# A change to a kernel

A Trainium2 kernel in raw Bass. Each change is traced through the code before it is run; then its result is given, and at the end why.

## The inputs

From the reference program:

~~~python
D_MODEL = 1024
BATCH = 1
SEQ = 256
DEPTH = 1
DEC_BATCH = 1
DEC_SEQ = 64
PAST_LEN = 256
CHUNK = 64
A_HEADS = 8
A_HEAD_DIM = 64
A_WIDTH = A_HEADS * A_HEAD_DIM
A_PAST_CHUNKS = 8
A_BAND = (A_PAST_CHUNKS + 1) * CHUNK
A_MAX_REL = 256
MLP_CHUNK = 128
MLP_GROUPS = 8
MLP_WIDTH = 512
MLP_GROUP_DIM = MLP_WIDTH // MLP_GROUPS
N_IN = 3 * A_WIDTH + 2 * MLP_WIDTH + 2 * D_MODEL
SPLIT_POINTS = (A_WIDTH, 2 * A_WIDTH, 3 * A_WIDTH, 3 * A_WIDTH + MLP_WIDTH,
                3 * A_WIDTH + 2 * MLP_WIDTH, 3 * A_WIDTH + 2 * MLP_WIDTH + D_MODEL)
N_EXPERTS = 64
TOP_K = 8
N_GROUPS = 8
TOPK_GROUPS = 4
EXPERT_DIM = 256
SHARED_DIM = 256
ROUTED_SCALE = 2.5
MOE_BLOCK = 256
PLE_DIM = 256
ALPHA = (2 * DEPTH) ** 0.25
BETA = (8 * DEPTH) ** -0.25
LN_EPS = 1e-5
kernel_name = 'streaming_hybrid_chunkattn_gmlp_moe_step'
~~~

The reference program's inputs, by name, type and shape:

~~~text
x_prompt: float32 [1, 256, 1024]
x_sample: float32 [1, 64, 1024]
cache_attn_k: float32 [1, 1, 256, 8, 64]
cache_attn_v: float32 [1, 1, 256, 8, 64]
p_prompt: float32 [1, 1, 256, 256]
p_sample: float32 [1, 1, 64, 256]
ln_in_g: float32 [1024]
ln_in_b: float32 [1024]
w_in: float32 [1, 1024, 4608]
attn_rel_bias: float32 [1, 8, 513]
mlp_ln_g: float32 [1, 512]
mlp_ln_b: float32 [1, 512]
mlp_w_s: float32 [1, 8, 128, 128]
mlp_b_s: float32 [1, 8, 128]
w_branch_a: float32 [1, 512, 1024]
w_branch_b: float32 [1, 512, 1024]
w_out: float32 [1, 1024, 1024]
ln1_g: float32 [1, 1024]
ln1_b: float32 [1, 1024]
router_w: float32 [1, 1024, 64]
router_bias: float32 [1, 64]
exp_w1: float32 [1, 64, 1024, 256]
exp_w3: float32 [1, 64, 1024, 256]
exp_w2: float32 [1, 64, 256, 1024]
shared_w1: float32 [1, 1024, 256]
shared_w3: float32 [1, 1024, 256]
shared_w2: float32 [1, 256, 1024]
ln2_g: float32 [1, 1024]
ln2_b: float32 [1, 1024]
ple_w_gate: float32 [1, 1024, 1024]
ple_w_proj: float32 [1, 256, 1024]
~~~

## The kernel

This version passes the check below. Parts that the changes do not touch are left out, as marked.

~~~python
from contextlib import ExitStack
import concourse.bass as bass
from concourse import mybir
F32 = mybir.dt.float32
F32R = mybir.dt.float32r
BF16 = mybir.dt.bfloat16
I32 = mybir.dt.int32
ALU = mybir.AluOpType
ACT = mybir.ActivationFunctionType
AX = mybir.AxisListType
ds = bass.ds
P = 128
ROWS = (128, 128, 64)
PAIRED = (128, 128, 128)
TOK = sum(ROWS)
HEADS, DH = 8, 64
EPS = 1e-5
ALPHA = 2.0 ** 0.25
SCALE = DH ** -0.5
ROUTED_SCALE = 2.5
MASKED = -1.0e30
def trunk_step(nc, x_prompt, x_sample, cache_k, cache_v, p_prompt, p_sample, ln_in_g, ln_in_b, w_in,
# ... lines 23 to 26 left out
    D = x_prompt.shape[2]
    KD = D // P
    N_IN = w_in.shape[2]
    CH = 256
    AW = HEADS * DH
    JW = AW // P
    NE = router_w.shape[2]
    HID = exp_w1.shape[3]
    GROUPS, PER_GROUP, KEEP_GROUPS = 8, NE // 8, 4
    SLOTS = 64
    PAIRS = NE // 2
    STEPS = PAIRS // 2
    MAX_ROUNDS = -(-TOK // SLOTS)
    TP = 3 * P
    REL = rel_bias.shape[2]
    PAD = 64
    PEXP = 2 * KD * HID + 2 * D
    Q0, K0, V0, U0, S0 = 0, 4, 8, 12, 16
    ZT = 28
    GATE_A = [V0 + j for j in range(4)] + [S0 + j for j in range(4)]
    GB0 = 20
    W_TILES = N_IN // P
    BRANCH_T = W_TILES
    OUT_T = BRANCH_T + KD
    SHARED_T = OUT_T + KD
    with ExitStack() as ctx:
        def sb(name, shape, dt=F32):
            return ctx.enter_context(nc.sbuf_tensor(name, shape, dt))
        def sem(name):
            return ctx.enter_context(nc.semaphore(name))
# ... lines 57 to 59 left out
        parts = sb("parts", [P, 2 * 3 * D], F32R)
# ... lines 61 to 63 left out
        split = sb("split", [P, 4, 2, 4 * P], F32R)
# ... lines 65 to 69 left out
        ident = sb("ident", [P, P])
# ... lines 71 to 83 left out
        lnincol = sb("lnincol", [P, 2, KD])
# ... lines 85 to 90 left out
        PS = ctx.enter_context(nc.psum_tensor("PS", [P, 8, 512], F32))
        def early(at, *shape, rows=P):
            n = 1
            for s in shape:
                n *= s
            v = ring[0:rows, at:at + n]
            if len(shape) == 2:
                return v.rearrange("p (a b) -> p a b", a=shape[0])
            if len(shape) == 3:
                return v.rearrange("p (a b c) -> p a b c", a=shape[0], b=shape[1])
            return v
# ... lines 102 to 117 left out
        lninrow = early(22016, P, rows=2 * KD)
# ... lines 119 to 123 left out
        yT = xs[:, :, :].rearrange("p t d -> p (t d)")[:, 0:KD * TOK].rearrange("p (k t) -> p k t", k=KD)
        outrows = PS[:, 0:6, :].rearrange("p (t b) s -> p t (b s)", t=3)
        def zv(at, n):
            return z[:, at:at + n]
# ... lines 128 to 152 left out
        gate_w = [ring[:, PEXP * e:PEXP * e + 4 * D].rearrange("p (k d) -> p k d", k=4) for e in range(2)]
# ... lines 154 to 162 left out
        GT = TOK + 2
# ... lines 164 to 168 left out
        def w13(pair, e, k):
            o = (2 * pair + e) * PEXP
            return ring[:, o:o + 2 * KD * HID].rearrange("p (m k h) -> p m k h", m=2, k=KD)[:, :, k, :]
        def w2(pair, e, k, half):
            o = (2 * pair + e) * PEXP + 2 * KD * HID + k * D + 512 * half
            return ring[:, o:o + 512]
        RW = PAD + REL
        rel_dram = nc.dram_tensor("rel_rows", (HEADS, RW), F32, kind="Internal")
        x_loaded = [sem(f"x_loaded{t}") for t in range(3)]
        lnin_loaded = sem("lnin_loaded")
        lnin_ps = sem("lnin_ps")
        lnin_turned = sem("lnin_turned")
        shift_ready = sem("shift_ready")
        rows_done = sem("rows_done")
        bank_free = sem("bank_free")
# ... lines 184 to 212 left out
        xT_ps = sem("xT_ps")
# ... lines 214 to 296 left out
        squared = sem("squared")
        var_ps = sem("var_ps")
        std2_ready = sem("std2_ready")
        offset_high = sem("offset_high")
        x2_high = sem("x2_high")
        x2_low = sem("x2_low")
        gate_scaled = sem("gate_scaled")
        yT_ready = sem("yT_ready")
        gate_high = sem("gate_high")
        gate_low = sem("gate_low")
        gate_used = sem("gate_used")
        gate_sig = sem("gate_sig")
        gate_rows = sem("gate_rows")
        y_ready = [sem(f"y_ready{t}") for t in range(3)]
        SHARED_BANK = (5, 6, 2, 3, 0, 1)
        PLE_BANK = (6, 7)
        MEAN_BANK, VAR_BANK = 5, 6
        GATE_BANK = (0, 1, 7, 0, 1, 7, 0, 1)
        GATE_GROUPS = ((0, 4), (4, 7), (7, 8))
        GATE_ORDER = [(t, h) for t in range(KD) for h in range(2)]
        SCAT_BANK = (2, 3, 7, 0, 1, 3, 7, 0)
        AHEAD = 5
        BRANCH_ORDER = (0, 2, 1, 3, 4, 6, 5, 7)
        CHUNK_STEPS = N_IN // CH // 2
        FIRST_STEPS = (S0 + JW) * P // CH // 2
        FIRST_T = 4 * FIRST_STEPS
        FIRST_HALVES = ((0, 0), (1, 0), (0, 1), (1, 1))
        GROUP_ORDER = (2, 0, 1)
        WL = 32
        block = ctx.enter_context(nc.Block())
        def cols(t):
            return slice(P * t, P * t + ROWS[t])
        def backwards(a, b):
            return slice(b - 1, a - 1 if a else None, -1)
        @block.sync
        def _(sp):
# ... lines 333 to 336 left out
            def load_chunk(c, first, second):
                sp.dma_start(wr[:, c, 0:4, :], first).then_inc(w_loaded[c], 16)
                sp.dma_start(wr[:, c, 4:KD, :], second).then_inc(w_loaded[c], 16)
# ... lines 340 to 343 left out
            def next_chunks(i):
                for c in range(2):
                    sp.wait_ge(w_low, 8 * i + 4 * c + 4)
                    n = ds((2 * i + c + 2) * CH, CH)
                    load_chunk(c, w_in_v[:, 0:4, n], w_in_v[:, 4:KD, n])
# ... lines 349 to 362 left out
            def up_loads(pair):
                n = KD * HID
                for e in range(2):
                    for m, wv in enumerate((w1_v, w3_v)):
                        o = (2 * pair + e) * PEXP + m * n
                        yield (ring[:, o:o + n], wv, e, w13_loaded[pair])
            def down_loads(pair):
                for e in range(2):
                    o = (2 * pair + e) * PEXP + 2 * KD * HID
                    yield (ring[:, o:o + 2 * D], w2_v, e, w2_loaded[pair])
            first = [(2 * j, x) for j in range(2) for x in up_loads(j)]
            first += [(2 * j, x) for j in range(2) for x in down_loads(j)]
            def first_expert_load(n=1):
                for _ in range(min(n, len(first))):
                    base, (dst, wv, e, s) = first.pop(0)
                    sp.dma_start(dst, wv[base + e]).then_inc(s, 16)
# ... lines 379 to 420 left out
            def expert_step(n, expert):
                for j in range(2):
                    sp.wait_ge(up_done[j], 2 * n)
                    for dst, wv, e, s in up_loads(j):
                        sp.dma_start(dst, wv[ds(expert + 2 * j + e, 1)].rearrange("o p n -> (o p) n")).then_inc(s, 16)
                for j in range(2):
                    sp.wait_ge(y_ps, 4 * n - 2 + 2 * j)
                    for dst, wv, e, s in down_loads(j):
                        sp.dma_start(dst, wv[ds(expert + 2 * j + e, 1)].rearrange("o p n -> (o p) n")).then_inc(s, 16)
# ... lines 430 to 435 left out
            for e in range(2):
                sp.dma_start(gate_w[e], gw_v[:, 4 * e:4 * e + 4, :]).then_inc(gate_loaded, 16)
            for g, (k0, k1) in enumerate(GATE_GROUPS):
                c = slice(P * k0, P * k1)
                for t in range(3):
                    sp.wait_ge(y_ready[t], g + 1)
                    out = y_prompt[0, P * t:P * (t + 1), c] if t < 2 else y_sample[0, :, c]
                    sp.dma_start(out, y_out[0:ROWS[t], t, c]).then_inc(y_stored, 16)
            sp.wait_ge(y_stored, 16 * 3 * len(GATE_GROUPS))
        @block.gpsimd
        def _(pool):
            pool.memset(ident[:, :], 0.0).then_inc(const_zero, 1)
            pool.memset(tri[:, :], 1.0).then_inc(const_zero, 1)
            pool.memset(onesb[:, :], 1.0)
# ... lines 450 to 456 left out
            pool.iota(round_thr[:, :], pattern=[[SLOTS, MAX_ROUNDS - 1]], base=SLOTS, channel_multiplier=0,
                      allow_small_or_imprecise_dtypes=True).then_inc(const_ready, 1)
            def low_half(raw, part, signal):
                part = part.rearrange("p h (k n) -> p h k n", k=4)
                pool.tensor_tensor(part[:, 1, :, :], raw, part[:, 0, :, :].bitcast(F32), ALU.subtract).then_inc(signal, 1)
            for n, (tile, half) in enumerate(FIRST_HALVES):
                pool.wait_ge(w_high, n + 1)
# ... lines 464 to 469 left out
            def toeplitz(dst, rows, par, keys, first):
                src = bass.AP(tensor=rel_dram, offset=par * RW + first - (rows - 1), ap=[[1, rows], [2 * RW, 4], [1, keys]])
                pool.dma_start(dst, src).then_inc(bias_loaded, 16)
            for par in range(2):
# ... lines 474 to 478 left out
                toeplitz(probs[:, 4 * par:4 * par + 4, :], DH, par, TOK, PAD)
            pool.wait_ge(lnin_turned, 1)
            pool.wait_ge(proj_free, 4 + 4)
            for t in range(3):
# ... lines 483 to 492 left out
            pool.wait_ge(weight_ready, 1)
            pool.tensor_tensor(probs, probs, srec[0:DH, 2, :].unsqueeze(2).to_broadcast([DH, HEADS, TOK]), ALU.mult).then_inc(prob_ready, 1)
            pool.wait_ge(weight_ready, 2)
            pool.tensor_tensor(prob0, prob0, srec[:, 1, :].unsqueeze(2).to_broadcast([P, HEADS, P]), ALU.mult).then_inc(prob_ready, 1)
            pool.wait_ge(ln_done, 3)
            pool.dma_start(new_mlp_prompt[0, 0], vn[:, 1, :]).then_inc(kv_stored, 16)
# ... lines 499 to 506 left out
            pool.wait_ge(router_high, 1)
            pool.tensor_tensor(rparts[:, 1, :, :], rw, rparts[:, 0, :, :].bitcast(F32), ALU.subtract).then_inc(router_low, 1)
            pool.wait_ge(w_low, 2 * SHARED_T + 4)
            for tile in range(2):
# ... lines 511 to 514 left out
            pool.tensor_tensor(xrows[:, 1, 0, :, :], xs[:, 0, :].rearrange("p (c k) -> p k c", k=KD),
                               xrows[:, 0, 0, :, :].bitcast(F32), ALU.subtract).then_inc(xrows_ready, 1)
            pool.memset(mean_w, 1.0 / D)
            pool.wait_ge(acc_scaled, 3)
            pool.wait_ge(shared_copied, KD)
            pool.wait_ge(pick_bf_ready, 3)
            pool.tensor_tensor(accT[:, 0:6, :], accT[:, 0:6, :], wr1[:, 0:6 * TOK].rearrange("p (k t) -> p k t", k=6), ALU.add)\
                .then_inc(shared_added, 1)
            for k in (6, 7):
                pool.tensor_tensor(accT[:, k, :], accT[:, k, :], sharedT[k], ALU.add).then_inc(shared_added, 1)
            for tile in range(2, KD):
                for half in range(2):
                    pool.wait_ge(gate_high, GATE_ORDER.index((tile, half)) + 1)
                    low_half(gate_w[half][:, :, P * tile:P * (tile + 1)], split[:, 2 * (tile % 2) + half, :, :], gate_low)
        @block.scalar
        def _(act):
            for i, v in enumerate((ln_in_g, ln_in_b)):
                act.dma_start(lninrow[KD * i:KD * (i + 1), :], v.rearrange("(k p) -> k p", k=KD)).then_inc(lnin_loaded, 16)
            act.dma_start(relpad[:, PAD:PAD + REL], rel_bias[0]).then_inc(rel_loaded, 16)
            def norm_std(n, preload=True):
                if preload:
                    nc.scalar.preload_act_table(ACT.Sqrt)
                act.wait_ge(var_ready, n)
                nc.scalar.activation(std[:, :], vareps[:, :], ACT.Sqrt).then_inc(std_ready, 1)
            def high(tile, half, load, reused, place=None):
                place = (tile if place is None else place) % 4
                act.wait_ge(w_loaded[place // 2], load)
                if reused:
                    act.wait_ge(half_used, 2 * (tile - 2) + half + 1)
                c = place // 2
                raw = wr[:, c, 4 * half:4 * half + 4, P * (place % 2):P * (place % 2) + P]
                nc.scalar.activation(split[:, 2 * (place % 2) + half, 0, :].rearrange("p (k n) -> p k n", k=4), raw, ACT.Copy)\
                    .then_inc(w_high, 1)
            nc.scalar.preload_act_table(ACT.Sqrt)
            def row_std(t):
                n = ROWS[t]
                act.wait_ge(var_ready, t + 1)
                nc.scalar.activation(std[0:n, t:t + 1], vareps[0:n, t:t + 1], ACT.Sqrt).then_inc(std_ready, 1)
            for t in range(2):
                row_std(t)
                act.wait_ge(shift_ready, t + 1)
                nc.scalar.activation(xs[:, t, :], xs[:, t, :], ACT.Identity, bias=shift[:, t:t + 1], scale=rstd[:, t:t + 1])\
                    .then_inc(rows_done, 1)
            def high_x(k):
                nc.scalar.activation(xT[:, 0, k, :], PS[:, k, 0:TOK], ACT.Identity, bias=lnincol[:, 1, k:k + 1], scale=lnincol[:, 0, k:k + 1])\
                    .then_inc(xT_high, 1)
            high(0, 0, WL, False)
            row_std(2)
            high(1, 0, WL, False)
            high(0, 1, WL, False)
            high(1, 1, WL, False)
            act.wait_ge(lnin_turned, 1)
            act.wait_ge(xT_ps, 3)
            for k in range(KD):
                if k == KD - 1:
                    act.wait_ge(bank_free, 1)
                high_x(k)
            def high_tile(ps_sem, ready, b, t):
                act.wait_ge(ps_sem, t + 1)
                src = PS[:, b:b + 2, :].rearrange("p b (k s) -> p (b k) s", k=4)[:, :, 0:ROWS[t]]
                nc.scalar.activation(xT[:, 0, :, cols(t)], src, ACT.Copy).then_inc(ready, 1)
# ... lines 576 to 586 left out
            def high_next(tile):
                for half in range(2):
                    high(tile + 2, half, WL * ((tile + 2) // 4 + 1), True)
# ... lines 590 to 620 left out
            def turned_probs(j):
                act.wait_ge(probT_ps, j + 1)
                b = 4 if j % 2 == 0 else 0
                nc.scalar.activation(probT[:, j, 0:2, :], PS[:, b:b + 2, 0:384], ACT.Copy).then_inc(probT_act, 1)
            def attention_high(j):
                act.wait_ge(oa_ps, j + 1)
                nc.scalar.activation(xT[:, 0, JW + j, :], PS[:, 7 if j % 2 == 0 else 3, 0:TOK], ACT.Copy).then_inc(oa_high, 1)
            turned_probs(0)
            nc.scalar.activation(zt[:, GB0:ZT, :], zt[:, GB0:ZT, :], ACT.Sigmoid).then_inc(sig_done, 1)
# ... lines 630 to 640 left out
            def high_m(i):
                act.wait_ge(half_used, 2 * BRANCH_T + (KD if i < 4 else 2 * KD))
                act.wait_ge(branch_free, 4 + i + 1)
                nc.scalar.activation(xT[:, 0, BRANCH_ORDER[i], :], mT[:, BRANCH_ORDER[i], :], ACT.Copy).then_inc(m_high, 1)
# ... lines 645 to 658 left out
            def embedding(k):
                act.wait_ge(ple_ps, k + 1)
                nc.scalar.activation(ple_early[k], PS[:, PLE_BANK[k % 2], 0:TOK], ACT.Copy).then_inc(ple_ready, 1)
# ... lines 662 to 697 left out
            def gathered(n, g):
                act.wait_ge(gather_ps, 4 * n + g + 1)
                nc.scalar.activation(xgT[:, 2 * g:2 * g + 2, :].rearrange("p k s -> p (k s)"), PS[:, g % 2, :], ACT.Copy)\
                    .then_inc(gathered_ready, 1)
# ... lines 702 to 710 left out
                def silu(j):
                    act.wait_ge(up_done[j], 2 * n + 2)
                    nc.scalar.activation(act_h[:, j, :], PS[:, 2 + j, 0:HID], ACT.Silu).then_inc(silu_done, 1)
                def hidden_T():
                    act.wait_ge(hidT_ps, n + 1)
                    nc.scalar.activation(hidT[:, :, :, :].rearrange("p a k s -> p (a k s)"), PS[:, 4, :], ACT.Copy)\
                        .then_inc(hidT_ready, 1)
                def hidden_T_of(j):
                    act.wait_ge(hidT_ps, n + j + 1)
                    nc.scalar.activation(hidT[:, j, :, :].rearrange("p k s -> p (k s)"), PS[:, 4, HID * j:HID * j + HID], ACT.Copy)\
                        .then_inc(hidT_ready, 1)
                def high(j, half):
                    act.wait_ge(y_ps, 4 * n + 2 * j + half + 1)
                    nc.scalar.activation(ysplit[:, j, 0, 512 * half:512 * half + 512], PS[:, 5 + half, :], ACT.Copy)\
                        .then_inc(y_high, 1)
# ... lines 726 to 746 left out
            def high_gate(tile, half, used=0):
                if used:
                    act.wait_ge(gate_used, used)
                nc.scalar.activation(split[:, 2 * (tile % 2) + half, 0, :].rearrange("p (k n) -> p k n", k=4),
                                     gate_w[half][:, :, P * tile:P * (tile + 1)], ACT.Copy).then_inc(gate_high, 1)
            act.wait_ge(gate_loaded, 32)
            act.wait_ge(scat_ps, (more + 1) * (KD * STEPS))
# ... lines 754 to 768 left out
            nc.scalar.preload_act_table(ACT.Sigmoid)
            def y_rows(g, t):
                act.wait_ge(gate_rows, 3 * g + t + 1)
                k0, k1 = GATE_GROUPS[g]
                nc.scalar.activation(y_out[0:ROWS[t], t, P * k0:P * k1], PS[0:ROWS[t], 2 + 3 * (g % 2) + t, 0:P * (k1 - k0)], ACT.Copy)\
                    .then_inc(y_ready[t], 1)
            for tile in range(KD):
                if 1 <= tile < KD - 2:
                    for half in range(2):
                        high_gate(tile + 2, half, 2 * tile + half + 1)
                act.wait_ge(gate_scaled, tile + 1)
                nc.scalar.activation(sgT[:, tile, 0:TOK], sgT[:, tile, 0:TOK], ACT.Sigmoid, bias=sgT[:, tile, TOK:TOK + 1]).then_inc(gate_sig, 1)
                for g in range(2):
                    if tile == GATE_GROUPS[g][1]:
                        for t in range(3 - g):
                            y_rows(g, t)
            for t in range(2):
                y_rows(2, t)
        @block.vector
        def _(dve):
            steps = {dve_step: 0, dve_last_step: 0}
            own = [dve_step]
            def step(ins):
                ins.then_inc(own[0], 1)
                steps[own[0]] += 1
                return steps[own[0]]
            def after(n):
                dve.wait_ge(own[0], n)
            def norm_statistics(x, width, rows_ready=None):
# ... lines 798 to 807 left out
                after(done)
                nc.vector.tensor_scalar(vareps[:, :], meanvar[:, :, 1], EPS, None, ALU.add).then_inc(var_ready, 1)
            def centre(x, vec, t, src=None):
                src = x if src is None else src
                return step(nc.vector.scalar_tensor_tensor(
                    out=x[0:ROWS[t], t, :], in0=src[0:ROWS[t], t, :], scalar=meanvar[0:ROWS[t], t, 0:1],
                    in1=vec[0:ROWS[t], 0, :], op0=ALU.subtract, op1=ALU.mult))
            def inverse_std(n):
                dve.wait_ge(std_ready, n)
                return step(nc.vector.reciprocal(rstd[:, :], std[:, :]))
            def scale(x, vec, t):
                nc.vector.scalar_tensor_tensor(
                    out=x[0:ROWS[t], t, :], in0=x[0:ROWS[t], t, :], scalar=rstd[0:ROWS[t], t:t + 1],
                    in1=vec[0:ROWS[t], 1, :], op0=ALU.mult, op1=ALU.add).then_inc(ln_done, 1)
            def norm(x, src, width, vec, loaded, n, rows_ready):
                norm_statistics(src, width, rows_ready)
# ... lines 824 to 834 left out
            def low(tile, half, place=None):
                place = (tile if place is None else place) % 4
                c = place // 2
                raw = wr[:, c, 4 * half:4 * half + 4, P * (place % 2):P * (place % 2) + P]
                parts = split[:, 2 * (place % 2) + half, :, :].rearrange("p h (k n) -> p h k n", k=4)
                dve.wait_ge(w_high, 2 * tile + half + 1)
                nc.vector.tensor_tensor(parts[:, 1, :, :], raw, parts[:, 0, :, :].bitcast(F32), ALU.subtract).then_inc(w_low, 1)
            def low_xT(high_sem, ready, bank):
                for t in range(3):
                    dve.wait_ge(high_sem, t + 1)
                    b = bank(t)
                    src = PS[:, b:b + 2, :].rearrange("p b (k s) -> p (b k) s", k=4)[:, :, 0:ROWS[t]]
                    nc.vector.tensor_tensor(xT[:, 1, :, cols(t)], src, xT[:, 0, :, cols(t)].bitcast(F32), ALU.subtract)\
                        .then_inc(ready, 1)
            after(step(nc.vector.memset(meanvar[:, :, :], 1.0)))
            def row_variance(t):
                n = ROWS[t]
                dve.wait_ge(x_loaded[t], 16)
                for h in range(2):
                    counted = step(nc.vector.bn_stats(stats[0:n, t, h, :], xs[0:n, t, 512 * h:512 * h + 512]))
                after(counted)
                after(step(nc.vector.bn_aggr(meanvar[0:n, t, :], stats[0:n, t, :, :].rearrange("p a b -> p (a b)"))))
                nc.vector.tensor_scalar(vareps[0:n, t:t + 1], meanvar[0:n, t, 1:2], EPS, None, ALU.add).then_inc(var_ready, 1)
            def row_inverse(t):
                n = ROWS[t]
                dve.wait_ge(std_ready, t + 1)
                after(step(nc.vector.reciprocal(rstd[0:n, t:t + 1], std[0:n, t:t + 1])))
            for t in range(2):
                row_variance(t)
                row_inverse(t)
                nc.vector.scalar_tensor_tensor(out=shift[:, t:t + 1], in0=meanvar[:, t, 0:1], scalar=-1.0, in1=rstd[:, t:t + 1],
                                               op0=ALU.mult, op1=ALU.mult).then_inc(shift_ready, 1)
            row_variance(2)
            dve.wait_ge(lnin_ps, 1)
            nc.vector.tensor_copy(lnincol[:, :, :].rearrange("p i k -> p (i k)"), PS[:, 7, 384:384 + 2 * KD]).then_inc(lnin_turned, 1)
            row_inverse(2)
            nc.vector.tensor_scalar(xs[0:ROWS[2], 2, :], xs[0:ROWS[2], 2, :], meanvar[0:ROWS[2], 2, 0:1], rstd[0:ROWS[2], 2:3],
                                    ALU.subtract, ALU.mult).then_inc(last_rows_done, 1)
            for k in range(KD):
                dve.wait_ge(xT_high, k + 1)
                after(step(nc.vector.tensor_scalar(yT[:, k, :], PS[:, k, 0:TOK], lnincol[:, 0, k:k + 1], lnincol[:, 1, k:k + 1],
                                                   ALU.mult, ALU.add)))
                nc.vector.tensor_tensor(xT[:, 1, k, :], yT[:, k, :], xT[:, 0, k, :].bitcast(F32), ALU.subtract).then_inc(xT_ready, 1)
            dve.wait_ge(w_low, 4)
            for half in range(2):
                low(2, half)
            for c in range(2):
                dve.wait_ge(prep_ps, c + 1)
                nc.vector.tensor_copy(ckT[:, :, P * c:P * (c + 1)], PS[:, 6 + c, :].rearrange("p (j s) -> p j s", j=4))\
                    .then_inc(prep_ready, 1)
            for tile in range(3, 6):
                for half in range(2):
                    low(tile, half)
# ... lines 888 to 894 left out
            def scores(pr, ps, t):
                nc.vector.scalar_tensor_tensor(out=pr, in0=ps, scalar=SCALE, in1=pr, op0=ALU.mult, op1=ALU.add)\
                    .then_inc(score_ready, 1)
# ... lines 898 to 904 left out
            def low_next(tile):
                for half in range(2):
                    low(tile + 2, half)
# ... lines 908 to 920 left out
            def maximum(place):
                t = GROUP_ORDER[place]
                pr, n = group[t]
                m = step(nc.vector.tensor_reduce(smax[0:n, t, :], pr, AX.X, ALU.max))
                after(m)
                nc.vector.tensor_scalar(snegmax[0:n, t, :], smax[0:n, t, :], -1.0, None, ALU.mult).then_inc(negmax_ready, 1)
            def divide(place):
                t = GROUP_ORDER[place]
                pr, n = group[t]
                dve.wait_ge(exp_done, place + 1)
                ins = nc.vector.reciprocal(srec[0:n, t, :], ssum[0:n, t, :])
                if t:
                    ins.then_inc(weight_ready, 1)
                    return
                after(step(ins))
                nc.vector.tensor_tensor(pr, pr, srec[0:n, t, :].unsqueeze(2).to_broadcast([n, HEADS, pr.shape[2]]), ALU.mult)\
                    .then_inc(prob_ready, 1)
# ... lines 938 to 958 left out
            def sample_probT(j):
                dve.wait_ge(probT_ps, j + 1)
                b = 6 if j % 2 == 0 else 2
                ps = PS[:, b, 0:384].rearrange("p (e k) -> p e k", e=2)
                dst = probT[:, j, 2, :].rearrange("p (e k) -> p e k", e=2)
                nc.vector.tensor_copy(dst[:, :, 0:128], ps[:, :, 0:128])
                nc.vector.tensor_copy(dst[0:DH, :, 128:192], ps[0:DH, :, 128:192]).then_inc(probT_dve, 1)
            def attention_out(j):
                dve.wait_ge(oa_high, j + 1)
                nc.vector.tensor_tensor(xT[:, 1, JW + j, :], PS[:, 7 if j % 2 == 0 else 3, 0:TOK], xT[:, 0, JW + j, :].bitcast(F32),
                                        ALU.subtract).then_inc(oa_ready, 1)
            sample_probT(0)
            dve.wait_ge(mix_ps, 1)
            dve.wait_ge(bs_loaded, 32)
            nc.vector.tensor_tensor(mixed[:, :, 0:2 * P].rearrange("p g (t s) -> p g t s", t=2),
                                    PS[:, 0:4, 0:2 * P].rearrange("p g (t s) -> p g t s", t=2),
                                    bs_rows.unsqueeze(2).to_broadcast([P, 4, 2, P]), ALU.add)
            nc.vector.tensor_tensor(mixed[:, :, 2 * P:TOK], PS[:, 0:4, 2 * P:TOK], bs_rows[:, :, 0:64], ALU.add).then_inc(mix_taken, 1)
            dve.wait_ge(gelu_u, 1)
            dve.wait_ge(mix_taken, 1)
# ... lines 979 to 989 left out
            def low_m(i):
                dve.wait_ge(m_high, i + 1)
                m = BRANCH_ORDER[i]
                nc.vector.tensor_tensor(xT[:, 1, m, :], mT[:, m, :], xT[:, 0, m, :].bitcast(F32), ALU.subtract).then_inc(m_low, 1)
# ... lines 994 to 1027 left out
            def stage(f):
                done = [step(f(t, ROWS[t])) for t in range(3)]
                after(done[-1])
# ... lines 1031 to 1062 left out
            def shared_hidden(m):
                dve.wait_ge(shared_silu, m + 1)
                dve.wait_ge(half_used, 2 * SHARED_T + 2 * m + 6)
                nc.vector.tensor_tensor(hsT[:, m, :], hsT[:, m, :], PS[:, 2 + m, 0:TOK], ALU.mult).then_inc(shared_hid, 1)
            shared_hidden(0)
            dve.wait_ge(pos_ps, 1)
# ... lines 1069 to 1079 left out
            def picks(expert, to, signal, rows=ROWS):
                for t in range(3):
                    k = rows[t]
                    nc.vector.tensor_tensor(
                        to[0:k, t, :].rearrange("p (e s) -> p e s", s=SLOTS),
                        iota_slot[0:k, :].unsqueeze(1).to_broadcast([k, 4, SLOTS]),
                        pos[0:k, t, ds(expert, 4)].unsqueeze(2).to_broadcast([k, 4, SLOTS]), ALU.is_equal).then_inc(signal, 1)
            def slot_values():
                for e in range(2):
                    h = slice(64 * e, 64 * e + 64)
                    ps = PS[h, 4, 0:20].rearrange("p (j f) -> p j f", j=2)
                    nc.vector.tensor_reduce(slots[h, :, 0], ps[:, :, 5 * e:5 * e + 3], AX.X, ALU.add).then_inc(slots_ready, 1)
                    nc.vector.tensor_reduce(slots[h, :, 1], ps[:, :, 5 * e + 3:5 * e + 5], AX.X, ALU.add).then_inc(slots_ready, 1)
            picks(0, pick, pick_ready, PAIRED)
            for t in range(1, 3):
                dve.wait_ge(xrows_high, t + 1)
                x = xs[0:ROWS[t], t, :].rearrange("p (c k) -> p k c", k=KD)
                low = xrows[0:P, 1, 1, :, :] if t == 1 else xrows[64:P, 0, 2, :, :]
                nc.vector.tensor_tensor(low, x, xrows[0:ROWS[t], 0, t, :, :].bitcast(F32), ALU.subtract).then_inc(xrows_ready, 1)
            for i in range(3):
                for at, k in ((0, NE), (NE, 4)):
# ... lines 1101 to 1112 left out
            def expert_step(n, expert, last=False):
# ... lines 1114 to 1118 left out
                for j in range(2):
                    dve.wait_ge(silu_done, 2 * n + j + 1)
                    nc.vector.scalar_tensor_tensor(out=hid[:, j, :], in0=PS[:, 2 + j, HID:2 * HID],
                                                   scalar=slots[:, j, 0:1], in1=act_h[:, j, :],
                                                   op0=ALU.mult, op1=ALU.mult).then_inc(hid_ready, 1)
                for j in range(2):
                    if j and not last:
# ... lines 1126 to 1128 left out
                    for half in range(2):
                        dve.wait_ge(y_high, 4 * n + 2 * j + half + 1)
                        c = slice(512 * half, 512 * half + 512)
                        nc.vector.tensor_tensor(ysplit[:, j, 1, c], PS[:, 5 + half, :], ysplit[:, j, 0, c].bitcast(F32),
                                                ALU.subtract).then_inc(y_low, 1)
                for q in range(KD):
                    dve.wait_ge(scat_ps, KD * n + q + 1)
                    nc.vector.tensor_tensor(accT[:, q, :], accT[:, q, :], PS[:, SCAT_BANK[q], 0:TOK], ALU.add)\
                        .then_inc(acc_last if last else acc_added, 1)
                if not last:
                    picks(expert, pick_bf, pick_bf_ready)
# ... lines 1140 to 1151 left out
                    dve.sem_inc(dve_rounds, 1)
                    with dve.Fori(0, STEPS) as i:
                        expert_step(r * STEPS + i + STEPS - 1, 4 * i + 4)
            expert_step(more * STEPS + STEPS - 1, None, last=True)
            own[0] = dve_last_step
            def low_gate(tile, half):
                parts = split[:, 2 * (tile % 2) + half, :, :].rearrange("p h (k n) -> p h k n", k=4)
                dve.wait_ge(gate_high, GATE_ORDER.index((tile, half)) + 1)
                nc.vector.tensor_tensor(parts[:, 1, :, :], gate_w[half][:, :, P * tile:P * (tile + 1)],
                                        parts[:, 0, :, :].bitcast(F32), ALU.subtract).then_inc(gate_low, 1)
            for tile in range(2):
                for half in range(2):
                    low_gate(tile, half)
            dve.wait_ge(offset_high, 1)
            nc.vector.tensor_tensor(gateT[:, 1, :, TOK:GT], ln2col[:, 1, :].unsqueeze(2).to_broadcast([P, KD, 2]),
                                    gateT[:, 0, :, TOK:GT].bitcast(F32), ALU.subtract)
            dve.wait_ge(mean_ps, 1)
            nc.vector.memset(rstdT[:, TOK:GT], 1.0)
            def low_x2(k):
                dve.wait_ge(x2_high, k + 1)
                nc.vector.scalar_tensor_tensor(out=gateT[:, 1, k, 0:TOK], in0=accT[:, k, :], scalar=ln2col[:, 0, k:k + 1],
                                               in1=gateT[:, 0, k, 0:TOK].bitcast(F32), op0=ALU.mult, op1=ALU.subtract).then_inc(x2_low, 1)
            for k in range(KD):
                nc.vector.tensor_tensor(accT[:, k, :], accT[:, k, :], PS[:, MEAN_BANK, 0:TOK], ALU.subtract).then_inc(centred_x2, 1)
                if k:
                    low_x2(k - 1)
            low_x2(KD - 1)
            dve.wait_ge(std2_ready, 1)
            after(step(nc.vector.reciprocal(rstdT[:, 0:TOK], stdT)))
            def scale_gate(tile):
                dve.wait_ge(gate_used, 2 * tile + 2)
                nc.vector.tensor_tensor(sgT[:, tile, :], PS[:, GATE_BANK[tile], 0:GT], rstdT, ALU.mult).then_inc(gate_scaled, 1)
            def scale_x2(k):
                return step(nc.vector.scalar_tensor_tensor(out=accT[:, k, :], in0=accT[:, k, :], scalar=ln2col[:, 0, k:k + 1], in1=rstdT[:, 0:TOK],
                                                           op0=ALU.mult, op1=ALU.mult))
            def sample_rows(g):
                t = 2
                dve.wait_ge(gate_rows, 3 * g + t + 1)
                k0, k1 = GATE_GROUPS[g]
                nc.vector.tensor_copy(y_out[0:ROWS[t], t, P * k0:P * k1], PS[0:ROWS[t], 2 + 3 * (g % 2) + t, 0:P * (k1 - k0)])\
                    .then_inc(y_ready[t], 1)
            dve.wait_ge(squared, KD)
            for tile in range(KD):
                scale_gate(tile)
                scaled = scale_x2(tile)
                dve.wait_ge(gate_sig, tile + 1)
                after(step(nc.vector.tensor_tensor(sgT[:, tile, 0:TOK], sgT[:, tile, 0:TOK], pleT[:, tile, :], ALU.mult)))
                after(scaled)
                nc.vector.scalar_tensor_tensor(out=sgT[:, tile, 0:TOK], in0=accT[:, tile, :], scalar=ln2col[:, 1, tile:tile + 1],
                                               in1=sgT[:, tile, 0:TOK], op0=ALU.add, op1=ALU.add).then_inc(yT_ready, 1)
            sample_rows(1)
            sample_rows(2)
        @block.tensor
        def _(pe):
            def transpose_rows(src, t, bank, signal):
                for k in range(KD):
                    ins = pe.transpose(PS[:, bank + k // 4, P * (k % 4):P * (k % 4) + ROWS[t]],
                                       src[0:ROWS[t], t, P * k:P * (k + 1)], ident[0:ROWS[t], 0:ROWS[t]])
                ins.then_inc(signal, 1)
            def fill(n, bank, at=0):
                for i in range(n):
                    ins = pe.matmul(PS[:, bank, at:at + P], ident[:, :], ident[:, :], start=True, stop=True)
                return ins
            pe.wait_ge(const_ready, 1)
            pe.wait_ge(var_ready, 1)
            fill(9, 6, 384)
            for t in range(3):
                if t == 2:
                    pe.wait_ge(lnin_loaded, 32)
                    pe.transpose(PS[:, 7, 384:384 + 2 * KD], lninrow, ident[0:2 * KD, 0:2 * KD]).then_inc(lnin_ps, 1)
                    pe.wait_ge(last_rows_done, 1)
                else:
                    pe.wait_ge(rows_done, t + 1)
                for k in range(KD):
                    ins = pe.transpose(PS[:, k, cols(t)], xs[0:ROWS[t], t, P * k:P * (k + 1)], ident[0:ROWS[t], 0:ROWS[t]])
                ins.then_inc(xT_ps, 1)
                if t < 2:
                    fill((2, 6)[t], 6, 384)
            fill(14, 7, 384).then_inc(bank_free, 1)
            def chunk_products(tile, k):
                if k % 4 == 0:
                    pe.wait_ge(w_low, FIRST_HALVES.index((tile, k // 4)) + 1)
                w = split[:, 2 * tile + k // 4, :, P * (k % 4):P * (k % 4 + 1)]
                for wp, xp in ((0, 0), (0, 1), (1, 0)):
                    ins = pe.matmul(PS[:, tile, 0:TOK], w[:, wp, :], xT[:, xp, k, :], start=(k == 0 and (wp, xp) == (0, 0)),
                                    stop=(k == KD - 1 and wp == 1))
                return ins
            for s in range(KD + 2):
# ... lines 1240 to 1253 left out
            def products(out, s, k0, start, stop, ready=None):
                for k in range(4):
                    if ready:
                        pe.wait_ge(ready, (1, 3, 3, 4, 5, 7, 7, 8)[k0 + k])
                    w = split[:, s, :, P * k:P * (k + 1)]
                    for wp, xp in ((0, 0), (0, 1), (1, 0)):
                        ins = pe.matmul(out, w[:, wp, :], xT[:, xp, k0 + k, :], start=(start and k == 0 and (wp, xp) == (0, 0)),
                                        stop=(stop and k == 3 and wp == 1))
                return ins
            def project(first, end, free, freed=0):
                with pe.Fori(first, end) as i:
                    for b in range(4):
                        pe.wait_ge(free, 4 * (i - first + freed) + b + 1)
                        for half in range(2):
                            pe.wait_ge(w_low, 2 * (4 * i + b) + half + 1)
                            products(PS[:, b, 0:TOK], 2 * (b % 2) + half, 4 * half, half == 0, half == 1).then_inc(half_used, 1)
            def tile_in(tile, bank):
                for half in range(2):
                    pe.wait_ge(w_low, 2 * tile + half + 1)
                    products(PS[:, bank, 0:TOK], 2 * (tile % 2) + half, 4 * half, half == 0, half == 1).then_inc(half_used, 1)
            def rows_of(first, t, bank):
                for j in range(JW):
                    ins = pe.transpose(PS[0:ROWS[t], bank, P * j:P * (j + 1)], zt[:, first + j, cols(t)], ident[:, :])
                ins.then_inc(tok_ps, 1)
            def query(h, t):
                return qback[64 * (h % 2):64 * (h % 2) + 64, h // 2, cols(t)]
            def head(tile, h, c):
                return zt[64 * (h % 2):64 * (h % 2) + 64, tile + h // 2, c]
# ... lines 1282 to 1398 left out
            def out_half(tile, half, ready=None):
                pe.wait_ge(w_low, 2 * (OUT_T + tile) + half + 1)
                return products(PS[:, tile % 4, 0:TOK], 2 * (tile % 2) + half, 4 * half, half == 0, half == 1, ready)
# ... lines 1402 to 1419 left out
            def embed(k):
                if k > 1:
                    pe.wait_ge(ple_ready, k - 1)
                for m in range(2):
                    ins = pe.matmul(PS[:, PLE_BANK[k % 2], 0:TOK], proj_w[:, m, P * k:P * (k + 1)], pT[:, m, :],
                                    start=(m == 0), stop=(m == 1))
                ins.then_inc(ple_ps, 1)
# ... lines 1427 to 1444 left out
            def shared_tile(b, halves=(0, 1)):
                for half in halves:
                    pe.wait_ge(w_low, 2 * (SHARED_T + b) + half + 1)
                    products(PS[:, b, 0:TOK], 2 * (b % 2) + half, 4 * half, half == 0, half == 1).then_inc(half_used, 1)
# ... lines 1449 to 1469 left out
            def gather(n, g):
                for k in range(2):
                    for part, t in ((0, 0), (1, 0), (0, 1), (1, 1), (0, 2)):
                        ins = pe.matmul(PS[:, g % 2, 256 * k:256 * k + 256], xrows[:, part, t, 2 * g + k, :],
                                        pick[:, t, :], start=(t == 0 and part == 0), stop=(t == 2))
                ins.then_inc(gather_ps, 1)
            def slot_table(expert):
                for j in range(2):
                    for t in range(3):
                        ins = pe.matmul(PS[:, 4, 10 * j:10 * j + 10], pick_bf[0:ROWS[t], t, P * j:P * (j + 1)],
                                        attrs[0:ROWS[t], t, ds(expert + 2 * j, 2), :].rearrange("p e f -> p (e f)"),
                                        start=(t == 0), stop=(t == 2))
                ins.then_inc(table_ps, 1)
            def shared_down(k):
                for m in range(2):
                    ins = pe.matmul(PS[:, SHARED_BANK[k % 6], 0:TOK], sw2[:, m, P * k:P * (k + 1)], hsT[:, m, :],
                                    start=(m == 0), stop=(m == 1))
                ins.then_inc(shared_ps, 1)
            further = []
            def expert_step(n, expert, first=False, last=False):
                def up(j, ks):
                    for k in ks:
                        if k == 0:
                            pe.wait_ge(w13_loaded[j], 64 * (n + 1))
                        for e in range(2):
                            c = slice(64 * e, 64 * e + 64)
                            ins = pe.matmul(PS[c, 2 + j, :], xgT[:, k, P * j + 64 * e:P * j + 64 * e + 64], w13(j, e, k),
                                            start=(k == 0), stop=(k == KD - 1))
                        if k % 4 == 3:
                            ins.then_inc(up_done[j], 1)
                def turn_hidden(pairs_of=(0, 1)):
                    pe.wait_ge(hid_ready, 2 * n + pairs_of[-1] + 1)
                    for j in pairs_of:
                        for k in range(2):
                            ins = pe.transpose(PS[:, 4, HID * j + P * k:HID * j + P * (k + 1)], hid[:, j, k::2], ident[:, :])
                    ins.then_inc(hidT_ps, 1)
                def down(j, half):
                    for k in range(2):
                        for e in range(2):
                            c = slice(64 * e, 64 * e + 64)
                            ins = pe.matmul(PS[c, 5 + half, :], hidT[:, j, k, c], w2(j, e, k, half), start=(k == 0), stop=(k == 1))
                    ins.then_inc(y_ps, 1)
                def gather_next(g):
                    if g >= 2:
                        pe.wait_ge(gathered_ready, 4 * n + g + 3)
                    gather(n + 1, g)
                def scatter(q, j):
                    if j == 0 and q >= AHEAD:
                        pe.wait_ge(*((acc_last, q - AHEAD + 2) if last else (acc_added, KD * n + q - AHEAD + 3)))
                    for part in range(2):
                        ins = pe.matmul(PS[:, SCAT_BANK[q], 0:TOK], ysplit[:, j, part, P * q:P * (q + 1)], scat[:, j, 0:TOK],
                                        start=(j == 0 and part == 0), stop=(j == 1 and part == 1))
                    if j == 1:
                        ins.then_inc(scat_ps, 1)
# ... lines 1524 to 1602 left out
            def gate_chunk(tile, k):
                w = split[:, 2 * (tile % 2) + k // 4, :, P * (k % 4):P * (k % 4 + 1)]
                for wp, xp in ((0, 0), (0, 1), (1, 0)):
                    ins = pe.matmul(PS[:, GATE_BANK[tile], 0:GT], w[:, wp, :], gateT[:, xp, k, :], start=(k == 0 and (wp, xp) == (0, 0)),
                                    stop=(k == KD - 1 and wp == 1))
                if k % 4 == 3:
                    ins.then_inc(gate_used, 1)
            def gate_turn(g):
                k0, k1 = GATE_GROUPS[g]
                pe.wait_ge(yT_ready, k1)
                if g == 2:
                    for t in range(3):
                        pe.wait_ge(y_ready[t], 1)
                for t in range(3):
                    for j in range(k0, k1):
                        ins = pe.transpose(PS[0:ROWS[t], 2 + 3 * (g % 2) + t, P * (j - k0):P * (j - k0 + 1)], sgT[:, j, cols(t)],
                                           ident[:, :])
                    ins.then_inc(gate_rows, 1)
            pe.wait_ge(gate_low, 4)
            fill(8, 7)
            for k in range(KD):
                pe.wait_ge(x2_low, k + 1)
                gate_chunk(0, k)
                pe.wait_ge(squared, k + 1)
                ins = pe.matmul(PS[:, VAR_BANK, 0:TOK], mean_w, squares[:, k, :], start=(k == 0), stop=(k == KD - 1))
            ins.then_inc(var_ps, 1)
            for tile in range(1, KD):
                if tile > 2:
                    pe.wait_ge(gate_scaled, tile - 2)
                for k in range(KD):
                    if k % 4 == 0:
                        pe.wait_ge(gate_low, GATE_ORDER.index((tile, k // 4)) + 1)
                    gate_chunk(tile, k)
                for g in range(2):
                    if tile == GATE_GROUPS[g][1]:
                        gate_turn(g)
            gate_turn(2)
_INS = ["x_prompt", "x_sample", "cache_attn_k", "cache_attn_v", "p_prompt", "p_sample", "ln_in_g", "ln_in_b", "w_in",
        "attn_rel_bias", "mlp_ln_g", "mlp_ln_b", "mlp_w_s", "mlp_b_s", "w_branch_a", "w_branch_b", "w_out", "ln1_g", "ln1_b",
        "router_w", "router_bias", "exp_w1", "exp_w3", "exp_w2", "shared_w1", "shared_w3", "shared_w2", "ln2_g", "ln2_b",
        "ple_w_gate", "ple_w_proj"]
def kernel(**inputs):
    import numpy as _np
    import concourse.bacc as _bacc
    from concourse import mybir as _mybir
# ... lines 1648 to 1655 left out
    for name in _INS:
        a = _np.ascontiguousarray(inputs[name])
        arrays[f"in_{name}_dram"] = a
        args.append(nc.dram_tensor(f"in_{name}_dram", a.shape, _mybir.dt.from_np(a.dtype), kind="ExternalInput").ap())
    for i, shape in enumerate(outs):
        args.append(nc.dram_tensor(f"out_{i}_dram", shape, _mybir.dt.float32, kind="ExternalOutput").ap())
# ... lines 1662 to 1665 left out
~~~

## The check

Each version is built for the chip and then run in the instruction-level simulator with its race detector on. The run must end, and the outputs must be finite and agree with the reference within bounds. A version can fail by a data race, a semaphore race, a deadlock, NaN or inf, wrong values, a read of memory that it has not written, or a refusal by the build. The simulator fills memory that was never written with NaN and refuses most reads of bytes that still belong to an earlier tile.

## Change 1, to the kernel above

~~~diff
--- before.py
+++ after.py
@@ -303,7 +303,7 @@
         gate_scaled = sem("gate_scaled")
         yT_ready = sem("yT_ready")
         gate_high = sem("gate_high")
-        gate_low = sem("gate_low")
+        gate_low = [sem(f"gate_low{h}") for h in range(2)]
         gate_used = sem("gate_used")
         gate_sig = sem("gate_sig")
         gate_rows = sem("gate_rows")
@@ -523,9 +523,8 @@
             for k in (6, 7):
                 pool.tensor_tensor(accT[:, k, :], accT[:, k, :], sharedT[k], ALU.add).then_inc(shared_added, 1)
             for tile in range(2, KD):
-                for half in range(2):
-                    pool.wait_ge(gate_high, GATE_ORDER.index((tile, half)) + 1)
-                    low_half(gate_w[half][:, :, P * tile:P * (tile + 1)], split[:, 2 * (tile % 2) + half, :, :], gate_low)
+                pool.wait_ge(gate_high, GATE_ORDER.index((tile, 0)) + 1)
+                low_half(gate_w[0][:, :, P * tile:P * (tile + 1)], split[:, 2 * (tile % 2), :, :], gate_low[0])
         @block.scalar
         def _(act):
             for i, v in enumerate((ln_in_g, ln_in_b)):
@@ -558,8 +557,8 @@
             def high_x(k):
                 nc.scalar.activation(xT[:, 0, k, :], PS[:, k, 0:TOK], ACT.Identity, bias=lnincol[:, 1, k:k + 1], scale=lnincol[:, 0, k:k + 1])\
                     .then_inc(xT_high, 1)
+            row_std(2)
             high(0, 0, WL, False)
-            row_std(2)
             high(1, 0, WL, False)
             high(0, 1, WL, False)
             high(1, 1, WL, False)
@@ -778,12 +777,12 @@
                         high_gate(tile + 2, half, 2 * tile + half + 1)
                 act.wait_ge(gate_scaled, tile + 1)
                 nc.scalar.activation(sgT[:, tile, 0:TOK], sgT[:, tile, 0:TOK], ACT.Sigmoid, bias=sgT[:, tile, TOK:TOK + 1]).then_inc(gate_sig, 1)
-                for g in range(2):
-                    if tile == GATE_GROUPS[g][1]:
-                        for t in range(3 - g):
-                            y_rows(g, t)
-            for t in range(2):
-                y_rows(2, t)
+                if tile == 5:
+                    for t in range(3):
+                        y_rows(0, t)
+            for g in range(1, 3):
+                for t in range(2):
+                    y_rows(g, t)
         @block.vector
         def _(dve):
             steps = {dve_step: 0, dve_last_step: 0}
@@ -864,17 +863,26 @@
                 row_inverse(t)
                 nc.vector.scalar_tensor_tensor(out=shift[:, t:t + 1], in0=meanvar[:, t, 0:1], scalar=-1.0, in1=rstd[:, t:t + 1],
                                                op0=ALU.mult, op1=ALU.mult).then_inc(shift_ready, 1)
-            row_variance(2)
             dve.wait_ge(lnin_ps, 1)
             nc.vector.tensor_copy(lnincol[:, :, :].rearrange("p i k -> p (i k)"), PS[:, 7, 384:384 + 2 * KD]).then_inc(lnin_turned, 1)
+            row_variance(2)
             row_inverse(2)
             nc.vector.tensor_scalar(xs[0:ROWS[2], 2, :], xs[0:ROWS[2], 2, :], meanvar[0:ROWS[2], 2, 0:1], rstd[0:ROWS[2], 2:3],
                                     ALU.subtract, ALU.mult).then_inc(last_rows_done, 1)
-            for k in range(KD):
+            def scaled_x(k):
                 dve.wait_ge(xT_high, k + 1)
-                after(step(nc.vector.tensor_scalar(yT[:, k, :], PS[:, k, 0:TOK], lnincol[:, 0, k:k + 1], lnincol[:, 1, k:k + 1],
-                                                   ALU.mult, ALU.add)))
+                return step(nc.vector.tensor_scalar(yT[:, k, :], PS[:, k, 0:TOK], lnincol[:, 0, k:k + 1], lnincol[:, 1, k:k + 1],
+                                                    ALU.mult, ALU.add))
+            def low_x(k, scaled):
+                after(scaled)
                 nc.vector.tensor_tensor(xT[:, 1, k, :], yT[:, k, :], xT[:, 0, k, :].bitcast(F32), ALU.subtract).then_inc(xT_ready, 1)
+            low_x(0, scaled_x(0))
+            scaled = scaled_x(1)
+            for k in range(1, KD):
+                this = scaled
+                if k < KD - 1:
+                    scaled = scaled_x(k + 1)
+                low_x(k, this)
             dve.wait_ge(w_low, 4)
             for half in range(2):
                 low(2, half)
@@ -1158,7 +1166,7 @@
                 parts = split[:, 2 * (tile % 2) + half, :, :].rearrange("p h (k n) -> p h k n", k=4)
                 dve.wait_ge(gate_high, GATE_ORDER.index((tile, half)) + 1)
                 nc.vector.tensor_tensor(parts[:, 1, :, :], gate_w[half][:, :, P * tile:P * (tile + 1)],
-                                        parts[:, 0, :, :].bitcast(F32), ALU.subtract).then_inc(gate_low, 1)
+                                        parts[:, 0, :, :].bitcast(F32), ALU.subtract).then_inc(gate_low[half if tile > 1 else 1], 1)
             for tile in range(2):
                 for half in range(2):
                     low_gate(tile, half)
@@ -1176,6 +1184,7 @@
                 if k:
                     low_x2(k - 1)
             low_x2(KD - 1)
+            low_gate(2, 1)
             dve.wait_ge(std2_ready, 1)
             after(step(nc.vector.reciprocal(rstdT[:, 0:TOK], stdT)))
             def scale_gate(tile):
@@ -1194,6 +1203,8 @@
             for tile in range(KD):
                 scale_gate(tile)
                 scaled = scale_x2(tile)
+                if 1 <= tile < KD - 2:
+                    low_gate(tile + 2, 1)
                 dve.wait_ge(gate_sig, tile + 1)
                 after(step(nc.vector.tensor_tensor(sgT[:, tile, 0:TOK], sgT[:, tile, 0:TOK], pleT[:, tile, :], ALU.mult)))
                 after(scaled)
@@ -1214,11 +1225,13 @@
                 return ins
             pe.wait_ge(const_ready, 1)
             pe.wait_ge(var_ready, 1)
-            fill(9, 6, 384)
+            fill(2, 6, 384)
+            pe.wait_ge(lnin_loaded, 32)
+            pe.transpose(PS[:, 7, 384:384 + 2 * KD], lninrow, ident[0:2 * KD, 0:2 * KD]).then_inc(lnin_ps, 1)
+            fill(4, 6, 384)
+            pe.wait_ge(lnin_turned, 1)
             for t in range(3):
                 if t == 2:
-                    pe.wait_ge(lnin_loaded, 32)
-                    pe.transpose(PS[:, 7, 384:384 + 2 * KD], lninrow, ident[0:2 * KD, 0:2 * KD]).then_inc(lnin_ps, 1)
                     pe.wait_ge(last_rows_done, 1)
                 else:
                     pe.wait_ge(rows_done, t + 1)
@@ -1226,8 +1239,8 @@
                     ins = pe.transpose(PS[:, k, cols(t)], xs[0:ROWS[t], t, P * k:P * (k + 1)], ident[0:ROWS[t], 0:ROWS[t]])
                 ins.then_inc(xT_ps, 1)
                 if t < 2:
-                    fill((2, 6)[t], 6, 384)
-            fill(14, 7, 384).then_inc(bank_free, 1)
+                    fill((1, 5)[t], 6, 384)
+            fill(8, 7, 384).then_inc(bank_free, 1)
             def chunk_products(tile, k):
                 if k % 4 == 0:
                     pe.wait_ge(w_low, FIRST_HALVES.index((tile, k // 4)) + 1)
@@ -1618,7 +1631,7 @@
                         ins = pe.transpose(PS[0:ROWS[t], 2 + 3 * (g % 2) + t, P * (j - k0):P * (j - k0 + 1)], sgT[:, j, cols(t)],
                                            ident[:, :])
                     ins.then_inc(gate_rows, 1)
-            pe.wait_ge(gate_low, 4)
+            pe.wait_ge(gate_low[1], 4)
             fill(8, 7)
             for k in range(KD):
                 pe.wait_ge(x2_low, k + 1)
@@ -1630,12 +1643,12 @@
                 if tile > 2:
                     pe.wait_ge(gate_scaled, tile - 2)
                 for k in range(KD):
-                    if k % 4 == 0:
-                        pe.wait_ge(gate_low, GATE_ORDER.index((tile, k // 4)) + 1)
+                    if k % 4 == 0 and tile > 1:
+                        pe.wait_ge(gate_low[k // 4], tile - 1 if k == 0 else tile + 3)
                     gate_chunk(tile, k)
-                for g in range(2):
-                    if tile == GATE_GROUPS[g][1]:
-                        gate_turn(g)
+                if tile == 5:
+                    gate_turn(0)
+            gate_turn(1)
             gate_turn(2)
 _INS = ["x_prompt", "x_sample", "cache_attn_k", "cache_attn_v", "p_prompt", "p_sample", "ln_in_g", "ln_in_b", "w_in",
         "attn_rel_bias", "mlp_ln_g", "mlp_ln_b", "mlp_w_s", "mlp_b_s", "w_branch_a", "w_branch_b", "w_out", "ln1_g", "ln1_b",
~~~

### Trace

1. The diff, hunk by hunk.
- `gate_low` becomes two semaphores.
- Pool's loop over gate tiles 2..7 keeps only half 0, on `gate_low[0]`.
- ACT: `row_std(2)` moves ahead of `high(0, 0, ...)`.
- ACT: `y_rows(0, t)` moves from tile 4 to tile 5; groups 1 and 2 follow the loop.
- DVE: the `lnincol` copy goes before `row_variance(2)`.
- DVE: the `yT`/`xT` low pass becomes a two-stage pipeline (`scaled_x`, `low_x`).
- DVE: `low_gate` signals `gate_low[1]`, and gains tile 2 half 1 and tiles 3..7 half 1.
- PE: the `lninrow` transpose moves ahead of the x transposes, followed by a wait on `lnin_turned`; `fill` counts shrink.
- PE: gate waits are rewritten; `gate_turn(0)` follows tile 5, `gate_turn(1)` follows the loop.

2. Counts on `gate_low`. Pool adds one per tile to `gate_low[0]`: tile 2 gives 1, tile 7 gives 6. PE asks `tile - 1` at k=0: 1 for tile 2, 4 for tile 5, 6 for tile 7. On `gate_low[1]`, `half if tile > 1 else 1` sends the first four calls to index 1 (count 4), then tile 2 half 1 gives 5, and tile 7 gives 10. PE asks `tile + 3` at k=4: 5, 8, 10. Tile 1 has no wait of its own, but `pe.wait_ge(gate_low[1], 4)` covers both its halves. Each semaphore has one incrementing engine, so no other increment can meet a wait. The counts match.

3. Can a new `low_gate` overwrite a slot PE still reads? Tile 3 half 1 writes `split[:, 3, ...]`, last used by tile 1 half 1. DVE first waits `gate_high` at index 7+1 = 8. ACT raised that after `high_gate(3, 1, 4)`, meaning `gate_used >= 4`, which is tile 1's second half finished. The last trip, tile 7 in iteration 5, waits 16, behind `gate_used >= 12`, tile 5 finished. Pool writes the other half index, so the two engines do not meet. The raw operand `gate_w[1]` is read earlier by ACT under `gate_loaded`, and `gate_high` carries that order. Closed.

4. Does moving half 1 onto DVE form a cycle? `low_gate(2, 1)` needs `gate_high` 6. The ACT call for tile 2 is in left-out lines 754 to 768; the printed loop starts at tile 3, so that call precedes the loop. Slot reuse needs tile 0 consumed, which needs `x2_low` 8, all issued before `low_gate(2, 1)`, and `squared`, which DVE itself waits for and does not produce in the printed lines. Nothing printed makes ACT depend on DVE here before `gate_scaled`.
In iteration 1, DVE needs `gate_high` 8. ACT raises it before waiting `gate_scaled >= 2`, after `gate_sig` 1, which needs `gate_scaled` 1 from iteration 0. In iteration 5, ACT raises 16 before its `y_rows`. PE tile 5 needs tile 5's halves, made by DVE in iteration 3. No cycle.

5. Does the later `y_rows(0)` hang or clash? ACT in iteration 5 waits `gate_rows` 1..3. PE's `gate_turn(0)` after tile 5 waits `yT_ready >= 4`, from DVE iteration 3, which needs `gate_sig` 4, already past. It writes banks 2, 3, 4; the gate products running meanwhile use 0, 1 and 7. `gate_turn(1)` writes 5, 6, 7 after `yT_ready >= 7`, hence after `scale_gate(5)` read bank 7. Its place after tile 7 is where the old test `tile == GATE_GROUPS[1][1]` put it. `gate_turn(2)` reuses 2..4 after every `y_ready[t] >= 1`.
Can `y_ready[2]` reach 1 through DVE's `sample_rows(1)` first? That follows `gate_sig` 8, which ACT raises after `y_rows(0, 2)`; the Trainium skill's PSUM page gives ACT a strict FIFO. The increments are ordered.

6. Early `lnin` transpose. PE waits `const_ready` and `lnin_loaded` 32, so `ident` and both DMAs are complete. It writes bank 7 columns 384..399. DVE copies them after `lnin_ps`, and PE only then, after `lnin_turned`, writes x transposes, including bank 7. The PSUM page says that two engines in one bank and quadrant collide even on disjoint columns; this wait keeps them apart. The `fill(4, 6, 384)` in between is in bank 6, which nobody reads yet.
Deadlock? DVE reaches the copy after rows 0 and 1, needing `std_ready` 2 from ACT, which needs only `shift_ready` 1 before it. ACT's row scaling does not need PE. PE's wait on `var_ready` 1 is met by row 0. Good.

7. `row_std(2)` before the `high` calls: it waits `var_ready` 3, from `row_variance(2)`, which needs `x_loaded[2]` and the earlier copy. No printed step upstream of these needs `w_high`. The SP load order is in left-out lines 333 to 336. `w_high` still counts in `FIRST_HALVES` order, so Pool's waits keep their meaning.

8. The pipelined low pass. Order on DVE: scaled 0, low 0, scaled 1, scaled 2, low 1, ..., scaled 7, low 6, low 7. In the last trip k=7, no new `scaled_x` is made and `this` holds step 7's value. Each `after(scaled)` waits the exact count of its own producer, so the same-engine read-after-write on `yT` is held by a semaphore, as the VectorE page demands.
Does reading bank k+1 early collide with ACT? `scaled_x(k + 1)` waits `xT_high` k+2, so ACT has left that bank. Bank 7 is also past `bank_free`. PE's chunk products sit in lines 1240 to 1253, left out; `xT_ready` j still implies the reads of banks 0..j-1 are finished, and reads only move earlier relative to it.
`yT` aliases `xs`: 2560 elements over the rows. `xT_high` follows `xT_ps` 3, so PE has finished reading `xs`. ACT's next `high_x` needs no DVE step, so waiting one ahead cannot stall.

9. Operands are existing shapes on engines already used for them: VectorE SBUF subtracts starting at partition 0. One semaphore is added; the total cannot be formed from the printed lines.

10. Weighing: no place fails. The riskiest access is PE's x transposes into bank 7 after DVE's `lnincol` read, closed by `pe.wait_ge(lnin_turned, 1)`; next is DVE's new write into `split`, closed by the `gate_high` wait. The remaining doubt rests in left-out lines. The forecast is that the version passes.

Verdict before the run: it passes the check (chance of passing: 91 in 100).

### Result

The version passed the check.

## Why change 1 passed

A near version failed with a data race:

~~~text
PsumBankConflict: PSUM bank conflict (core 0): DVE READ(PS) and the earlier PE WRITE(PS) both use PSUM bank 7, partitions 0-31, and nothing orders them: the earlier instruction is PE instruction #22 and engine DVE is only synchronized with PE instructions through #13.
Prior Instruction I-2243 :  PE Matmult out=[dt.float32@PS_set+3712:[[4096, 128], [1, 128]]] in=[dt.float32@ident_set:[[128, 128], [1, 128]], dt.float32@xs_set+1920:[[3072, 128], [1, 128]]] start_tensor_calc=True stop_tensor_calc=True is_transpose=True tile_size=(128, 128) tile_position=(0, 0)  update:S[xT_ps]++1
[cut]
~~~

From that version to this one:

~~~diff
--- before.py
+++ after.py
@@ -864,7 +864,7 @@
                 nc.vector.scalar_tensor_tensor(out=shift[:, t:t + 1], in0=meanvar[:, t, 0:1], scalar=-1.0, in1=rstd[:, t:t + 1],
                                                op0=ALU.mult, op1=ALU.mult).then_inc(shift_ready, 1)
-            row_variance(2)
             dve.wait_ge(lnin_ps, 1)
             nc.vector.tensor_copy(lnincol[:, :, :].rearrange("p i k -> p (i k)"), PS[:, 7, 384:384 + 2 * KD]).then_inc(lnin_turned, 1)
+            row_variance(2)
             row_inverse(2)
             nc.vector.tensor_scalar(xs[0:ROWS[2], 2, :], xs[0:ROWS[2], 2, :], meanvar[0:ROWS[2], 2, 0:1], rstd[0:ROWS[2], 2:3],
@@ -1226,5 +1226,9 @@
             pe.wait_ge(const_ready, 1)
             pe.wait_ge(var_ready, 1)
+            fill(2, 6, 384)
+            pe.wait_ge(lnin_loaded, 32)
+            pe.transpose(PS[:, 7, 384:384 + 2 * KD], lninrow, ident[0:2 * KD, 0:2 * KD]).then_inc(lnin_ps, 1)
             fill(4, 6, 384)
+            pe.wait_ge(lnin_turned, 1)
             for t in range(3):
                 if t == 2:
@@ -1235,7 +1239,4 @@
                     ins = pe.transpose(PS[:, k, cols(t)], xs[0:ROWS[t], t, P * k:P * (k + 1)], ident[0:ROWS[t], 0:ROWS[t]])
                 ins.then_inc(xT_ps, 1)
-                if t == 0:
-                    pe.wait_ge(lnin_loaded, 32)
-                    pe.transpose(PS[:, 7, 384:384 + 2 * KD], lninrow, ident[0:2 * KD, 0:2 * KD]).then_inc(lnin_ps, 1)
                 if t < 2:
                     fill((1, 5)[t], 6, 384)
~~~

The weakest place is PSUM bank 7. PE puts the `lninrow` transpose in columns 384 to 399 and DVE copies it out, while the x transposes with `k` = 7 write the same bank. `pe.wait_ge(lnin_turned, 1)` stands before all of them, and `lnin_turned` is raised by the copy itself.

The near version transposed `lninrow` after the eight x transposes of `t == 0`, with no wait for the copy. Counting from 1, four fills, eight transposes and `lninrow` make #13, which is what DVE knew through `lnin_ps`. One fill and eight transposes of `t` = 1 follow, so #22 is `k` = 7. The message agrees: PS offset 3712 is 7 × 512 + 128, the input offset 1920 is 1024 + 896, and #22 updates `xT_ps`. The printed part does not name the DVE read, but it can only be the `lnincol` copy: DVE's next reads of bank 7 wait for `xT_high`, which ACT raises after `xT_ps` 3, past #22.

The columns are disjoint, but the Trainium skill's PSUM page makes bank × quadrant the unit of collision, and the message applies it. In the original kernel the copy preceded DVE's `last_rows_done`, which PE awaited before the `t == 2` transposes. Moving `row_variance(2)` only lets the copy run earlier.

The trace in hindsight. The forecast was right, and step 6 decided it: it named the bank, the disjoint columns and the wait.

Step 4 is false in "PE tile 5 needs tile 5's halves, made by DVE in iteration 3". DVE makes only half 1, by `low_gate(5, 1)`; half 0 comes from Pool, after `gate_high` 11. No cycle follows, since ACT raises 11 in iteration 3 after `gate_used` 7.

Step 6 is too narrow in "which needs only `shift_ready` 1 before it". `row_std` also waits for `var_ready` 1 and 2; DVE raises both before it waits for `std_ready` 2, so no deadlock follows.

Steps 4, 7 and 8 leaned on left-out lines: the ACT call for tile 2, the SP load order and the chunk products. The pass settles these for the simulator; no run on a chip is shown.

To carry over. When a small PE result is moved earlier into a PSUM bank that later PE writes also use, check that PE waits for the other engine's read of it, even where the columns are disjoint.
